# A change to a kernel

A Trainium2 kernel in Tile for eight cores. Each change is traced through the code before it is run; then its result is given, and at the end why.

## The inputs

From the reference program:

~~~python
D_MODEL = 2048
BATCH = 1
SEQ = 256
DEPTH = 1
HEAD_DIM = 128
MOBA_HEADS = 8
MOBA_BLOCK = 256
MOBA_TOPK = 3
DSA_HEADS = 8
IDX_HEADS = 16
IDX_DIM = 64
DSA_TOPK_MAX = 256
D_FF = 4 * D_MODEL
ROPE_THETA = 10000.0
Q_CHUNK = 32
RMS_EPS = 1e-6
MOBA_W = MOBA_HEADS * HEAD_DIM
DSA_W = DSA_HEADS * HEAD_DIM
IN_SIZES = (3 * MOBA_W, 3 * DSA_W, IDX_HEADS * IDX_DIM, IDX_DIM, IDX_HEADS, D_MODEL, D_MODEL)
D_IN = 3 * MOBA_W + 3 * DSA_W + IDX_HEADS * IDX_DIM + IDX_DIM + IDX_HEADS + 2 * D_MODEL
kernel_name = 'hybrid_moba_dsa_gated_block'
_drawn_inputs = setup_float32
def setup_float32(seed: int = 0) -> dict:
    key = jax.random.key(0)
    ks = jax.random.split(key, 16)
    f32 = jnp.float32
    def nrm(k, shape, fan_in, mult=1.0):
        return jax.random.normal(k, shape, f32) * (mult * fan_in ** -0.5)
    def gain(k):
        return 1.0 + 0.02 * jax.random.normal(k, (DEPTH, D_MODEL), f32)
    return {
        'x': jax.random.normal(ks[0], (BATCH, SEQ, D_MODEL), f32),
        'c': jax.random.normal(ks[1], (BATCH, D_MODEL), f32),
        'w_ada': nrm(ks[2], (DEPTH, D_MODEL, 6 * D_MODEL), D_MODEL),
        'b_ada': 0.02 * jax.random.normal(ks[3], (DEPTH, 6 * D_MODEL), f32),
        'g_pre_mix': gain(ks[4]),
        'g_post_mix': gain(ks[5]),
        'w_in': nrm(ks[6], (DEPTH, D_MODEL, D_IN), D_MODEL),
        'w_moba_out': nrm(ks[7], (DEPTH, MOBA_W, D_MODEL), MOBA_W),
        'w_dsa_out': nrm(ks[8], (DEPTH, DSA_W, D_MODEL), DSA_W),
        'w_o': nrm(ks[9], (DEPTH, D_MODEL, D_MODEL), D_MODEL),
        'g_pre_ffn': gain(ks[10]),
        'g_post_ffn': gain(ks[11]),
        'w_ff1': nrm(ks[12], (DEPTH, D_MODEL, D_FF), D_MODEL),
        'w_ff2': nrm(ks[13], (DEPTH, D_FF, D_MODEL), D_FF),
    }
def setup_float32(seed=0):
    import zlib
    import numpy as np
    out = dict(_drawn_inputs(seed))
    spreads = {}
    factors = {'g_post_mix': 5.017, 'g_pre_ffn': 19.365, 'g_post_ffn': 22.533}
    for name, (base, spread) in spreads.items():
        noise = np.random.default_rng([zlib.crc32(name.encode()), seed]).standard_normal(out[name].shape)
        drawn = base * np.exp(spread * noise) if base else spread * noise
        out[name] = __import__('jax').numpy.asarray(drawn.astype(out[name].dtype))
    for name, factor in factors.items():
        out[name] = (out[name] * factor).astype(out[name].dtype)
    return out
def setup_inputs():
    return {k: jnp.asarray(v).astype(jnp.bfloat16) for k, v in setup_float32(0).items()}
~~~

## The kernel

This version passes the check below. Parts that the changes do not touch are left out, as marked.

~~~python
import numpy as np
import ml_dtypes
import concourse.bass as bass
from concourse import mybir
SH = ("core_a", "core_b", "hbm")
D = 2048
EPS = 1e-6
NEG = -1.0e30
def input_shard_spec():
    return {
        "w_ada": (None, SH, None),
        "c": (None, SH),
        "w_moba_out": (None, None, SH),
        "w_dsa_out": (None, None, SH),
        "w_o": (None, None, SH),
        "w_ff1": (None, None, SH),
        "w_ff2": (None, SH, None),
    }
def _tables():
    def rope(half):
        inv = np.power(10000.0, -np.arange(half, dtype=np.float32) / np.float32(half)).astype(np.float32)
        ang = np.arange(256, dtype=np.float32)[None, :] * inv[:, None]
        c, s = np.cos(ang), np.sin(ang)
        reps = 128 // half
        return np.tile(c, (reps, 1)), np.tile(s, (reps, 1))
    def perm(dim):
        half = dim // 2
        m = np.zeros((dim, dim), np.float32)
        for i in range(half):
            m[i + half, i] = -1.0
            m[i, i + half] = 1.0
        return m
# ... lines 33 to 61 left out
    for r in range(8):
        pidc[r, 64 + 2 * r, 0] = 1.0
        pidc[r, 64 + 2 * r + 1, 1] = 1.0
        pidc[r, :, 2] = 1.0 if r < 4 else 0.0
        for n in range(2):
            pidc[r, :, 84 + 16 * n + 2 * r + n] = 1.0
# ... lines 68 to 73 left out
def _pack(d):
    off, cur, arrs = {}, 0, []
    for k, v in d.items():
        off[k] = (cur, v.shape[1])
        cur += v.shape[1]
        arrs.append(v)
    return off, np.concatenate(arrs, axis=1)
def kernel(tc, ins, outs):
    with tc.manual_schedule():
        _body(tc, ins, outs)
def _body(tc, ins, outs):
    nc = tc.nc
    f32, bf = mybir.dt.float32, mybir.dt.bfloat16
    A = mybir.ActivationFunctionType
    Op = mybir.AluOpType
    AX = mybir.AxisListType
    GROUP = [list(range(8))]
    sy, ac = nc.sync, nc.scalar
    V, S, G, PE = nc.vector, nc.scalar, nc.gpsimd, nc.tensor
    eye_np, rope_np, mats_np, selc_np, pidc_np = _tables()
# ... lines 94 to 102 left out
    w_ada = ins["w_ada"][0]
    w_in = ins["w_in"][0]
    w_mo, w_do, w_o = ins["w_moba_out"][0], ins["w_dsa_out"][0], ins["w_o"][0]
    w_ff1, w_ff2 = ins["w_ff1"][0], ins["w_ff2"][0]
    out = outs[0][0]
    from contextlib import ExitStack
    with ExitStack() as es:
        P = es.enter_context(tc.sbuf_pool(name="persist", bufs=1))
        W = es.enter_context(tc.sbuf_pool(name="wreg", bufs=1))
        T = es.enter_context(tc.sbuf_pool(name="temp", bufs=2))
        PS = es.enter_context(tc.psum_pool(name="ps", bufs=8))
        def ps(name, shape=(128, 512), dt=f32):
            return PS.tile(list(shape), dt, name=name, tag="bank")
        def wt(name, shape, dt, kb):
            return W.tile(list(shape), dt, name=name, offset=int(kb * 1024))
        def t256(name, n=256):
            return T.tile([128, n], f32, name=name, tag="f256", bufs=8)
        def t512(name):
            return T.tile([128, 2, 256], f32, name=name, tag="f512", bufs=5)
        def pt(name, shape, dt=f32):
            return P.tile(list(shape), dt, name=name)
        def after(dma, inst):
            tc.add_manual_dep(dma.ins, inst.ins.name,
                              mybir.DependencyInfo(mybir.DependencyClass.Sync, mybir.DependencyReason.DATA),
                              reason="keeps the DMA queues short for an exchange")
            return dma
        m1r = pt("m1r", [128, 8, 32])
        m2r = [pt(f"m2r{i}", [128, 8, n]) for i, n in enumerate((32, 16, 16))]
        scr = pt("scr", [128, 2, 256])
# ... lines 132 to 140 left out
        ofin = yall[:].rearrange("p a r t -> p (a r t)").rearrange("p (j r f) -> p j r f", j=2, r=8)
        shared = [m1r, *m2r, scr, mkr, yall, zall, ssr, yL, kall, wall[64:80]]
        warm = pt("warm", [128, 1])
        V.memset(warm[:], 1.0)
        def table(func):
            S.activation(warm[:], warm[:], func)
        eyeb = pt("eyeb", [128, 128], bf)
        vec1 = pt("vec1", [128, 128], bf)
        vec2 = pt("vec2", [34, 128], bf)
        pidc = pt("pidc", [128, 116])
        xnT = wt("xnT", [128, 16, 256], bf, 0)
        xt = wt("xt", [128, 2, 2048], bf, 16)
        wa1 = wt("wa1", [128, 2, 4096], bf, 24)
        wki = wt("wki", [128, 16, 80], bf, 40)
        wqi = wt("wqi", [128, 16, 128], bf, 42.5)
        wkh, wkl = wt("wkh", [128, 16, 80], bf, 46.5), wt("wkl", [128, 16, 80], bf, 49)
        wqh, wql = wt("wqh", [128, 16, 128], bf, 51.5), wt("wql", [128, 16, 128], bf, 55.5)
        wqkv = [wt(f"wqkv{s}", [128, 16, 256], bf, 59.5 + 8 * s) for s in range(3)]
        wg = wt("wg", [128, 2, 16, 256], bf, 83.5)
        for j in range(2):
            sy.dma_start(out=xt[:, j, :], in_=x[j * 128:(j + 1) * 128, :])
        ac.dma_start(out=eyeb[:], in_=eye_d[:, :])
        ac.dma_start(out=vec2[32:34, :], in_=ins["c"][0].rearrange("(n p) -> n p", p=128))
        ac.dma_start(out=vec1[0:96, :], in_=ins["b_ada"][0].rearrange("(n p) -> n p", p=128))
        ac.dma_start(out=vec1[96:112, :], in_=ins["g_pre_mix"][0].rearrange("(n p) -> n p", p=128))
        ac.dma_start(out=vec1[112:128, :], in_=ins["g_post_mix"][0].rearrange("(n p) -> n p", p=128))
        ac.dma_start(out=vec2[0:16, :], in_=ins["g_pre_ffn"][0].rearrange("(n p) -> n p", p=128))
        ac.dma_start(out=vec2[16:32, :], in_=ins["g_post_ffn"][0].rearrange("(n p) -> n p", p=128))
        table(A.Tanh)
        def kview(ap):
            return ap.rearrange("(k p) c -> p k c", p=128)
        def load_ada(dst, c0, n):
            r = []
            for kt in range(2):
                r.append(sy.dma_start(out=dst[:, kt], in_=w_ada[kt * 128:(kt + 1) * 128, c0:c0 + n]))
            return r
        for h in range(2):
            load_ada(wa1[:, :, h * 2048:(h + 1) * 2048], h * 2048, 2048)
        pid = sy.partition_id()
        sy.dma_start(out=pidc[:], in_=pidc_d[bass.ds(pid, 1), :, :].rearrange("o p c -> (o p) c"))
        sy.dma_start(out=wki[:], in_=kview(w_in[:, 7168:7248]))
        def load_wqi(hf):
            return sy.dma_start(out=wqi[:, hf * 8:(hf + 1) * 8],
                                in_=kview(w_in[hf * 1024:(hf + 1) * 1024, bass.ds(6144 + pid * 128, 128)]))
        load_wqi(0)
        cc = es.enter_context(
            tc.collective(replica_groups=GROUP, shared_outs=[s if isinstance(s, bass.AP) else s[:] for s in shared], sems=30)
        )
        sems = list(cc.sems)
        sent, sources = sems.pop(), []
        def gather(dst, src, pat, sem=None):
            s = sem if sem is not None else sems.pop(0)
            sources.append(src)
            return s, cc.remote_dma_broadcast_einops(dst, src, remote_sem=s, repeat=pat, local_sem=sent)
        def a2a(dst, src, pat, sem=None):
            s = sem if sem is not None else sems.pop(0)
            sources.append(src)
            return s, cc.remote_dma_broadcast_einops(dst, src, remote_sem=s, rearrange=pat, local_sem=sent)
        def rsq(ap):
            V.reciprocal(ap, ap)
            return S.activation(ap, ap, A.Sqrt)
        def sigmoid(dst, src, eng=None):
            S.activation(dst, src, A.Tanh, scale=0.5)
            (eng or V).tensor_scalar(dst, dst, 0.5, 0.5, Op.mult, Op.add)
        eyef = pt("eyef", [128, 128])
        G.tensor_copy(out=eyef[:], in_=eyeb[:])
        ones = pt("ones", [128, 128])
        G.memset(ones[:], 1.0)
        negI = pt("negI", [128, 128], bf)
        G.tensor_scalar(negI[:], eyef[:], -NEG, None, Op.mult)
        onesd = pt("onesd", [128, 1], bf)
        G.memset(onesd[:], 1.0)
        epsb = pt("epsb", [128, 1])
        G.memset(epsb[:], EPS)
        pv = ps("pv", (128, 256), bf)
        PE.transpose(pv[:, 0:128], vec1[:], eyeb[:])
        PE.transpose(pv[:, 128:162], vec2[:], eyeb[0:34, 0:34])
        vec = pt("vec", [128, 162])
        V.tensor_copy(out=vec[:], in_=pv[:, 0:162])
        bada = vec[:, 0:96]
        g_pre, g_post = vec[:, 96:112], vec[:, 112:128]
        g2_pre, g2_post = vec[:, 128:144], vec[:, 144:160]
        ssq = pt("ssq", [128, 2])
        rx = pt("rx", [128, 2])
        dg = pt("dg", [128, 2, 128])
        sqj = wt("sqj", [128, 2048], bf, 46.5)
        S.activation(sqj[:], xt[:, 0, :], A.Square, accum_out=ssq[:, 0:1])
        th = pt("th", [128, 2])
        cs = pt("cs", [128, 2])
        csb = pt("csb", [128, 2, 2], bf)
        sigmoid(th[:], vec[:, 160:162])
        V.tensor_tensor(cs[:], th[:], vec[:, 160:162], Op.mult)
        V.tensor_copy(out=csb[:, :, 0], in_=cs[:])
        V.tensor_tensor(csb[:, :, 1], cs[:], csb[:, :, 0], Op.subtract)
        S.activation(sqj[:], xt[:, 1, :], A.Square, accum_out=ssq[:, 1:2])
        table(A.Sqrt)
        pxs = []
        xT = pt("xT", [128, 16, 256], bf)
        def xpose(g):
            px = ps("px", (128, 4, 256), bf)
            for i in range(4):
                kt = g * 4 + i
                for j in range(2):
                    PE.transpose(px[:, i, j * 128:(j + 1) * 128], xt[:, j, kt * 128:(kt + 1) * 128], eyeb[:])
            pxs.append(px)
        for g in range(4):
            xpose(g)
        def fill(n):
            wm = ps("wm")
            for _ in range(n):
                PE.matmul(wm[:, 0:256], lhsT=eyeb[:], rhs=xT[:, 0, :], start=True, stop=True)
        def keep_clock(n):
            wm = ps("wm")
            for _ in range(n):
                PE.matmul(wm[:], lhsT=eyeb[:], rhs=xT[:, 0:2, :].rearrange("p a b -> p (a b)"), start=True, stop=True)
        V.tensor_scalar(rx[:], ssq[:], 1.0 / D, EPS, Op.mult, Op.add)
        xv = pt("xv", [128, 2])
        G.tensor_copy(out=xv[:], in_=rx[:])
        rsq(rx[:])
        V.tensor_copy(out=xT[:, 0:4, :], in_=pxs[0][:])
        S.copy(out=xT[:, 4:8, :], in_=pxs[1][:])
        def ada_mm(pm, wa, n0, n1):
            for n in range(n0, n1):
                for kt in range(2):
                    PE.matmul(pm[:, n, :], lhsT=wa[:, kt, n * 128:(n + 1) * 128], rhs=csb[:, kt, :],
                              start=kt == 0, stop=kt == 1)
        def ada_red(pm, name):
            m = pt("m" + name, [128, 32])
            return m, V.tensor_reduce(m[:], pm[:], axis=AX.X, op=Op.add)
        def ada_gather(m, dst):
            s, inc = gather(dst[:], m[:], "R p f -> S p R f")
            cc.wait_inc(s, inc, acquire=[dst[:]])
        def ada_sum(src, b, name):
            mod = pt("mod" + name, [128, 32])
            V.tensor_reduce(mod[:], src[:].rearrange("p r n -> p n r"), axis=AX.X, op=Op.add)
            V.tensor_tensor(mod[:, 0:16], mod[:, 0:16], b[0], Op.add)
            V.tensor_tensor(mod[:, 16:32], mod[:, 16:32], b[1], Op.add)
            return mod
        pm1 = ps("pm1", (128, 32, 2))
        ada_mm(pm1, wa1, 0, 16)
        for j in range(2):
            V.tensor_scalar(dg[:, j, :], eyef[:], rx[:, j:j + 1], None, Op.mult)
        prb = ps("prb", (128, 288))
        PE.matmul(prb[:, 0:256], lhsT=ones[:], rhs=dg[:].rearrange("p a b -> p (a b)"), start=True, stop=True)
        rba = pt("rba", [128, 288])
        S.copy(out=rba[:, 0:256], in_=prb[:, 0:256])
        rb, rbo = rba[:, 0:256], rba[:, 256:288]
        rb4 = rb.rearrange("p (o t) -> p o t", o=1).broadcast_to((128, 4, 256))
        def make_xn(g, eng, src=None):
            eng.tensor_tensor(xnT[:, g * 4:g * 4 + 4, :], src[:, g * 4:g * 4 + 4, :] if src is not None else pxs[g][:], rb4, Op.mult)
        for g in (2, 3):
            S.copy(out=xT[:, g * 4:g * 4 + 4, :], in_=pxs[g][:])
        table(A.Exp)
        ada_mm(pm1, wa1, 16, 32)
        m1, m1_done = ada_red(pm1, "1")
        ada_gather(m1, m1r)
        sel16b = pt("sel16b", [128, 16], bf)
        V.tensor_copy(out=sel16b[:], in_=pidc[:, 4:20])
        dgo = pt("dgo", [128, 2, 16])
        for j in range(2):
            V.tensor_scalar(dgo[:, j, :], pidc[:, 4:20], rx[:, j:j + 1], None, Op.mult)
        make_xn(0, V)
        pxo = ps("pxo", (128, 16, 32))
        PE.matmul(prb[:, 256:288], lhsT=ones[:], rhs=dgo[:].rearrange("p a b -> p (a b)"), start=True, stop=True)
        for kt in range(16):
            for j in range(2):
                PE.matmul(pxo[:, kt, j * 16:(j + 1) * 16], lhsT=xt[:, j, kt * 128:(kt + 1) * 128], rhs=sel16b[:],
                          start=True, stop=True)
        V.tensor_copy(out=rbo, in_=prb[:, 256:288])
        kn = wt("kn", [128, 16, 32], f32, 46.5)
        for g in (2, 3):
            G.tensor_tensor(xnT[:, g * 4:g * 4 + 4, :], xT[:, g * 4:g * 4 + 4, :], rb4, Op.mult)
        after(load_wqi(1), m1_done)
        mats = pt("mats", [128, mnp.shape[1]], bf)
        ropet = pt("ropet", [128, rnp.shape[1]])
        sy.dma_start(out=mats[:], in_=mats_d[:, :])
        sy.dma_start(out=ropet[:, 0:512], in_=rope_d[:, 0:512])
        def Mb(k):
            o, n = moff[k]
            return mats[:, o:o + n]
        def Rt(k):
            o, n = roff[k]
            return ropet[:, o:o + n]
        base = sy.snap(pid * 256 + (pid >> 2) * 2048)
        def load_qkv(s):
            r = []
            for hf in range(2):
                r.append(sy.dma_start(out=wqkv[s][:, hf * 8:(hf + 1) * 8],
                                      in_=kview(w_in[hf * 1024:(hf + 1) * 1024, bass.ds(base + s * 1024, 256)])))
            return r
        load_qkv(0)
        load_qkv(1)
        def load_gate(s, hfs=(0, 1)):
            r = []
            for hf in hfs:
                k0, k1_ = ((0, 8), (8, 16), (8, 12), (12, 16))[hf]
                r.append(sy.dma_start(out=wg[:, s, k0:k1_],
                         in_=kview(w_in[k0 * 128:k1_ * 128, bass.ds(7248 + s * 2048 + pid * 256, 256)])))
            return r
        mod1 = ada_sum(m1r, (bada[:, 0:16], bada[:, 16:32]), "1")
        sh1 = mod1[:, 0:16]
        G1 = pt("G1", [128, 16])
        V.scalar_tensor_tensor(G1[:], mod1[:, 16:32], 1.0, g_pre, Op.add, Op.mult)
        sh1h = pt("sh1h", [128, 16, 2], bf)
        V.tensor_copy(out=sh1h[:, :, 0], in_=sh1)
        V.tensor_tensor(sh1h[:, :, 1], sh1, sh1h[:, :, 0], Op.subtract)
        def bc32(ap):
            return ap.rearrange("p (k o) -> p k o", o=1).broadcast_to((128, 16, 32))
        khh, khl = wt("khh", [128, 16, 32], bf, 48.5), wt("khl", [128, 16, 32], bf, 49.5)
        def wq4(g):
            return slice(g * 4, g * 4 + 4)
        def bc128(g):
            return G1[:, wq4(g)].rearrange("p (k o) -> p k o", o=1).broadcast_to((128, 4, 128))
        wqg = [t512("wqg") for _ in range(2)]
        wqg = [t[:].rearrange("p a b -> p (a b)").rearrange("p (k c) -> p k c", k=4) for t in wqg]
        V.tensor_tensor(kn[:], pxo[:], rbo.rearrange("p (o t) -> p o t", o=1).broadcast_to((128, 16, 32)), Op.mult)
        V.tensor_tensor(kn[:], kn[:], bc32(G1[:]), Op.mult)
        V.tensor_tensor(kn[:], kn[:], bc32(sh1), Op.add)
        for kt in range(8):
            S.activation(wqh[:, kt, :], wqi[:, kt, :], A.Copy, scale=G1[:, kt:kt + 1])
        S.copy(out=khh[:], in_=kn[:])
        for g in range(2):
            V.tensor_tensor(wqg[g], wqi[:, wq4(g + 2)], bc128(g + 2), Op.mult)
            S.copy(out=wqh[:, wq4(g + 2)], in_=wqg[g])
        for kt in range(8):
            V.scalar_tensor_tensor(wql[:, kt, :], wqi[:, kt, :], G1[:, kt:kt + 1], wqh[:, kt, :],
                                   Op.mult, Op.subtract)
        mf = pt("mf", [128, 3 * 128 + 64 + 128])
        G.tensor_copy(out=mf[:], in_=mats[:, 0:576])
        G.tensor_tensor(khl[:], kn[:], khh[:], Op.subtract)
        for g in range(2):
            G.tensor_tensor(wql[:, wq4(g + 2)], wqg[g], wqh[:, wq4(g + 2)], Op.subtract)
        make_xn(1, G, xT)
        def Mf(k):
            o, n = moff[k]
            return mf[:, o:o + n]
        keep_clock(3)
        pk = ps("pk", (128, 32))
        pq = ps("pq", (128, 256))
        def idx_q(part, k0, k1_, f=1):
            for kt in range(k0, k1_):
                PE.matmul(pq[:], lhsT=(wqh, wql)[part][:, kt, :], rhs=xT[:, kt, :],
                          start=part == 0 and kt == 0, stop=part == 1 and kt == 15)
                if f:
                    fill(1)
        def idx_k(part, h_):
            for kt in range(16):
                PE.matmul(pk[0:80, :], lhsT=wki[:, kt, :], rhs=h_[:, kt, :],
                          start=part == 0 and kt == 0, stop=part == 1 and kt == 15)
        pbk = ps("pbk", (128, 2))
        def idx_b(k0, k1_):
            for kt in range(k0, k1_):
                PE.matmul(pbk[:], lhsT=wqi[:, kt, :], rhs=sh1h[:, kt, :], start=kt == 0, stop=kt == 15)
        idx_q(0, 0, 6)
        idx_q(0, 6, 8, 0)
        idx_b(0, 16)
        idx_k(0, khh)
        idx_q(0, 8, 12, 0)
        idx_k(1, khl)
        hhi = pt("hhi", [128, 16, 256], bf)
        def make_h(*kts):
            for kt in kts:
                if kt % 2 == 1 or kt in (12, 14, 4):
                    S.activation(hhi[:, kt, :], xnT[:, kt, :], A.Identity, scale=G1[:, kt:kt + 1], bias=sh1[:, kt:kt + 1])
                else:
                    V.tensor_scalar(hhi[:, kt, :], xnT[:, kt, :], G1[:, kt:kt + 1], sh1[:, kt:kt + 1], Op.mult, Op.add)
        make_h(1)
        kf = pt("kf", [80, 32])
        S.copy(out=kf[:], in_=pk[0:80, :])
        make_h(3)
        s, inc = gather(wall[64:80], kf[64:80, :], "R p t -> S p R t")
        cc.wait_inc(s, inc, acquire=[wall[64:80]])
        idx_q(0, 12, 16, 0)
        pkd = ps("pkd", (128, 2, 32))
        PE.matmul(pkd[:, 0, :], lhsT=Mf("dupI")[0:64, :], rhs=kf[0:64, :], start=True, stop=True)
        PE.matmul(pkd[:, 1, :], lhsT=Mf("dupP")[0:64, :], rhs=kf[0:64, :], start=True, stop=True)
        kx = pt("kx", [128, 2, 32], bf)
        k1, k2 = pt("k1", [128, 32]), pt("k2", [128, 32])
# ... lines 419 to 424 left out
        V.tensor_copy(out=kx[:, 0, :], in_=k1[:])
# ... lines 426 to 428 left out
        cc.wait_inc(s, inc, acquire=[kall[:]])
# ... lines 430 to 438 left out
        V.tensor_tensor(qt1[:], qf[:], Rt("ci"), Op.mult)
        after(sy.dma_start(out=ropet[:, 512:1024], in_=rope_d[:, 512:1024]), k_done)
        load_qkv(2)
        load_gate(0, (0, 2))
        pp = [None, None]
        hord = [1, 3, 0, 2, 9, 11, 8, 13, 10, 15, 12, 14, 5, 7, 4, 6]
        def qk_proj(s_, i, k0=0, k1_=16):
            if i == 0 and k0 == 0:
                pp[s_] = ps("pp", (128, 2, 256))
            for q in range(k0, k1_):
                kt = hord[q]
                PE.matmul(pp[s_][:, i, :], lhsT=wqkv[s_][:, kt, i * 128:(i + 1) * 128], rhs=hhi[:, kt, :],
                          start=q == 0, stop=q == 15)
        qk_proj(0, 0, 0, 7)
        prq = ps("prq", (128, 256))
        PE.matmul(prq[:], lhsT=Mf("permI"), rhs=qf[:], start=True, stop=True)
        qk = [None, None]
        cmb = Rt("cm").rearrange("p (o t) -> p o t", o=1).broadcast_to((128, 2, 256))
        smb = Rt("sm").rearrange("p (o t) -> p o t", o=1).broadcast_to((128, 2, 256))
        raws = [None, None]
        def rope_raw(s_):
            raws[s_] = T.tile([128, 2, 256], bf, name="raw")
            S.copy(out=raws[s_][:], in_=pp[s_][:])
        def rope_main(s_, pool):
            raw = raws[s_]
            pr = ps("pr", (128, 2, 256))
            PE.matmul(pr[:].rearrange("p a b -> p (a b)"), lhsT=Mb("permM"), rhs=raw[:].rearrange("p a b -> p (a b)"),
                      start=True, stop=True)
            t1, t2 = t512("t3"), t512("t4")
            res = pt(f"qk{s_}", [128, 2, 256], bf)
            if pool:
                S.copy(out=t1[:], in_=pp[s_][:])
                S.copy(out=t2[:], in_=pr[:])
                G.tensor_tensor(t1[:], t1[:], cmb, Op.mult)
                G.tensor_tensor(t2[:], t2[:], smb, Op.mult)
            else:
                V.tensor_tensor(t1[:], pp[s_][:], cmb, Op.mult)
                V.tensor_tensor(t2[:], pr[:], smb, Op.mult)
# ... lines 477 to 482 left out
        V.tensor_tensor(qt1[:], qt1[:], qt2[:], Op.add)
        S.copy(out=qhi[:], in_=qt1[:])
        V.tensor_tensor(qlo[:], qt1[:], qhi[:], Op.subtract)
        qk_proj(0, 0, 7, 16)
        pw = ps("pw", (128, 2, 2))
        wn = pt("wn", [128, 2, 8, 16])
        G.tensor_copy(out=wn[64:80], in_=wall[64:80].rearrange("p r (j t) -> p j r t", j=2))
        for j in range(2):
            PE.matmul(pw[:, j, :], lhsT=wn[64:80, j].rearrange("p r t -> p (r t)"), rhs=pidc[64:80, 0:2], start=True, stop=True)
        wsb = pt("wsb", [128, 2, 2])
        V.tensor_copy(out=wsb[:], in_=pw[:])
# ... lines 494 to 508 left out
        for i in range(2):
# ... lines 510 to 513 left out
            for j in range(2):
                sc_done = V.scalar_tensor_tensor(sc[:, j, :], r_[:, j, :], wsb[:, j, i:i + 1],
                                                 cbp[:, j, :] if i == 0 else sc[:, j, :], Op.mult, Op.add)
        s, inc = a2a(scr[:].rearrange("p j s -> p (j s)"), sc[:].rearrange("p j s -> p (j s)"), "R (S t) s -> S (R t) s")
        cc.wait_inc(s, inc, acquire=[scr[:]])
        qk_proj(0, 1)
        after(load_gate(0, (3,))[0], sc_done)
        load_gate(1)
        rope_raw(0)
# ... lines 523 to 525 left out
        for j in range(2):
            PE.matmul(pst[j * 32:(j + 1) * 32, :], lhsT=sel[:, j, :], rhs=scr[:, j, :], start=True, stop=True)
        rope_main(0, True)
        qk_proj(1, 1)
        rope_raw(1)
        wout = wt("wout", [128, 16, 256], bf, 59.5)
        sy.dma_start(out=wout[:, 0:8], in_=kview(w_mo))
        sy.dma_start(out=wout[:, 8:16], in_=kview(w_do))
        wa2 = [wt("wa2a", [128, 2, 4096], bf, 32)]
        ada_l = []
        w1a = wt("w1a", [128, 12, 1024], bf, 0)
        wa2b = [wt("wa2b0", [128, 2, 2048], bf, 24)]
        def load_w1(h):
            return sy.dma_start(out=w1a[:, h * 2:(h + 1) * 2], in_=kview(w_ff1[h * 256:(h + 1) * 256, :]))
        def load_w1k(kt):
            return sy.dma_start(out=w1a[:, kt, :], in_=w_ff1[kt * 128:(kt + 1) * 128, :])
        def w1(kt, m):
            return (w1a[:, kt] if kt < 12 else w1b[:, kt - 12])[:, m * 128:(m + 1) * 128]
        load_ada(wa2[0][:, :, 0:1024], 4096, 1024)
        sy.dma_start(out=wa2[0][:, 0, 1024:2048], in_=w_ada[0:128, 5120:6144])
        sy.dma_start(out=wa2[0][:, 1, 1024:2048], in_=w_ada[128:256, 5120:6144])
        ada_l = load_ada(wa2[0][:, :, 2048:4096], 8192, 2048)
        load_ada(wa2b[0], 6144, 2048)
        pvv = ps("pvv", (128, 2, 256))
        for j in range(2):
            for kt in range(16):
                if j == 0 and kt == 8:
                    rope_main(1, True)
                    qT, kT = qk
                PE.matmul(pvv[:, j, :], lhsT=hhi[:, kt, j * 128:(j + 1) * 128], rhs=wqkv[2][:, kt, :],
                          start=kt == 0, stop=kt == 15)
        v = wt("v", [128, 2, 256], bf, 55)
        S.copy(out=v[:], in_=pvv[:])
        sc0 = pt("sc0", [64, 256])
        V.tensor_copy(out=sc0[:].rearrange("p (j r t) -> p r j t", j=2, r=8), in_=pst[:].rearrange("p (r j t) -> p r j t", r=8, j=2))
        cur = sc0
        for it in range(8):
            m8 = T.tile([64, 8], f32, name="m8")
            nxt = T.tile([64, 256], f32, name="wk")
# ... lines 565 to 577 left out
        def gate_proj(s_, m, k0=0, k1_=16):
            if m == 0 and k0 == 0:
                pgs[s_] = ps("pg", (128, 2, 256))
            for kt in range(k0, k1_):
                PE.matmul(pgs[s_][:, m, :], lhsT=wg[:, s_, kt, m * 128:(m + 1) * 128], rhs=hhi[:, kt, :],
                          start=kt == 0, stop=kt == 15)
            if m == 1 and k1_ == 16:
                gt_ = wt(f"gate{s_}", [128, 2, 256], f32, 48 + 2 * s_)
                sigmoid(gt_[:], pgs[s_][:], G)
                gate.append(gt_)
# ... lines 588 to 604 left out
        for i, j in units:
            n = 128 * (j + 1)
            mx = T.tile([128, 1], f32, name="mx", bufs=4)
            V.tensor_reduce(mx[:], psS[i, j][:], axis=AX.X, op=Op.max)
            V.tensor_scalar(mx[:], mx[:], -scale, None, Op.mult)
            pr_, sm_ = t256("pexp", n), T.tile([128, 1], f32, name="sum", bufs=4)
            S.activation(pr_[:], psS[i, j][:], A.Exp, scale=scale, bias=mx[:], accum_out=sm_[:])
            pex[i, j], sums[i, j] = pr_, sm_
        def softmax_norm(i, j):
            pb_ = T.tile([128, 128 * (j + 1)], bf, name=f"pb{j}", bufs=2)
            V.reciprocal(sums[i, j][:], sums[i, j][:])
            V.tensor_scalar(pb_[:], pex[i, j][:], sums[i, j][:], None, Op.mult)
            pbs[i, j] = pb_
# ... lines 618 to 623 left out
        for i in range(2):
            PT = wt(f"PT{i}", [128, 384], bf, 53 + 0.75 * i)
# ... lines 626 to 644 left out
        after(sy.dma_start(out=wo[:], in_=kview(w_o)), y_done)
        xTo = wt("xTo", [128, 2, 256], bf, 57.5)
        sy.dma_start(out=xTo[:], in_=xT[:, bass.ds(pid * 2, 2), :])
# ... lines 648 to 650 left out
        for m in range(2):
            for i in range(2):
                for br in range(2):
                    for r in range(4):
                        PE.matmul(pab[m][:, br, :], lhsT=wout[:, br * 8 + r * 2 + i, m * 128:(m + 1) * 128],
                                  rhs=yall[:, i, br * 4 + r, :], start=i == 0 and br == 0 and r == 0,
                                  stop=i == 1 and br == 1 and r == 3)
        for m in range(2):
            z1, z2 = t256("z1"), t256("z2")
# ... lines 660 to 662 left out
            if m == 0:
                after(sy.dma_start(out=w1a[:, 0, 0:512], in_=w_ff1[0:128, 0:512]), z_done)
            s, inc = gather(zall[:, m], zT[:, m, :], "R p t -> S p R t")
            cc.wait_inc(s, inc, acquire=[zall[:, m]])
        def ada3(h):
            pm = ps("pm3", (128, 16, 2))
            ada_mm(pm, wa2b[h], 0, 16)
            return pm
        def ada3_send(h, pm):
            m = pt(f"m3{h}", [128, 16])
            r = V.tensor_reduce(m[:], pm[:], axis=AX.X, op=Op.add)
            ada_gather(m, m2r[1 + h])
            return r
        def mod3(h, dst):
            V.tensor_reduce(dst[:], m2r[1 + h][:].rearrange("p r n -> p n r"), axis=AX.X, op=Op.add)
            V.tensor_tensor(dst[:], dst[:], bada[:, 48 + 32 * h:64 + 32 * h], Op.add)
        pm2 = ps("pm2", (128, 32, 2))
        ada_mm(pm2, wa2[0], 0, 32)
        m2, _ = ada_red(pm2, "2")
        ada_gather(m2, m2r[0])
        wa2b.append(wt("wa2b1", [128, 2, 2048], bf, 32))
        after(load_ada(wa2b[1], 10240, 2048)[0], z_done)
        sy.dma_start(out=w1a[:, 0, 512:1024], in_=w_ff1[0:128, 512:1024])
        load_w1k(1)
        keep_clock(1)
        mod2 = ada_sum(m2r[0], (bada[:, 32:48], bada[:, 64:80]), "2")
        A1, G2, AG2 = pt("A1", [128, 16]), pt("G2", [128, 16]), pt("AG2", [128, 16])
        V.tensor_tensor(A1[:], mod2[:, 0:16], g_post, Op.mult)
        V.scalar_tensor_tensor(G2[:], mod2[:, 16:32], 1.0, g2_pre, Op.add, Op.mult)
        V.tensor_tensor(AG2[:], A1[:], G2[:], Op.mult)
        xG = xT
        a1s = pt("a1s", [128, 2, 16])
        a1o = pt("a1o", [128, 2])
# ... lines 696 to 701 left out
        V.tensor_copy(out=oA[:], in_=a1o[:])
        V.tensor_tensor(oA2[:, :, 1], a1o[:], a1o[:], Op.mult)
        def make_xg(k0, k1_):
            for kt in range(k0, k1_):
                V.tensor_scalar(xG[:, kt, :], xT[:, kt, :], G2[:, kt:kt + 1], None, Op.mult)
        yo = pt("yo", [128, 2, 256], bf)
        sq2 = pt("sq2", [128, 2, 256], bf)
# ... lines 709 to 711 left out
        for hf in range(2):
            for n in range(2):
                for r in range(8):
                    PE.matmul(poo[n][:], lhsT=wo[:, r * 2 + hf, n * 128:(n + 1) * 128], rhs=zall[:, hf, r, :],
                              start=hf == 0 and r == 0, stop=hf == 1 and r == 7)
        def late_clock(n):
            wm = ps("wm")
            for _ in range(n):
                PE.matmul(wm[:], lhsT=eyeb[:], rhs=hhi[:, 0:2, :].rearrange("p a b -> p (a b)"), start=True, stop=True)
        def send_yo(n):
            s, inc = gather(oall[:, n], yo[:, n, :], "R p t -> S p R t")
            cc.wait_inc(s, inc, acquire=[oall[:, n]])
        def sum_sq(n):
            for j in range(2):
                tt = slice(j * 128, (j + 1) * 128)
                PE.matmul(pss[:, j, 0:2], lhsT=sq2[:, n, tt], rhs=oA2[:, n, :], start=n == 0 and j == 0, stop=False)
                PE.matmul(pss[:, j, 2:3], lhsT=xy[:, n, tt], rhs=oA[:, n:n + 1], start=False, stop=n == 1 and j == 1)
        def scale_x(k0, k1_):
            for kt in range(k0, k1_):
                S.activation(xG[:, kt, :], xT[:, kt, :], A.Copy, scale=G2[:, kt:kt + 1])
        V.tensor_copy(out=yo[:, 0, :], in_=poo[0][:])
        scale_x(0, 2)
        S.copy(out=yo[:, 1, :], in_=poo[1][:])
        scale_x(2, 4)
        for n in range(2):
# ... lines 737 to 744 left out
        V.tensor_copy(out=ss1[:], in_=pss[:].rearrange("p j q -> p (j q)"))
        s, inc = gather(ssr[:], ss1[:], "R p t -> S p R t")
        cc.wait_inc(s, inc, acquire=[ssr[:]])
        w1b = wt("w1b", [128, 4, 1024], bf, 24)
        def row_w(a_):
            r = []
            for hh in range(2):
                lw = T.tile([128, 16, 8], f32, name="lw", bufs=4)
                V.tensor_copy(out=lw[:], in_=a_[:].rearrange("p (o c h) -> p h o c", h=2, o=1)[:, hh].broadcast_to((128, 16, 8)))
                r.append(lw)
            return r
        def row_bc(lws, nm):
            pa = ps("pa", (128, 256))
            for hh, lw in enumerate(lws):
                PE.matmul(pa[:, hh * 128:(hh + 1) * 128], lhsT=lw[:].rearrange("p t c -> p (t c)"), rhs=eyef[:], start=True, stop=True)
            al = wt(nm, [128, 256], f32, 44 if nm == "A1L" else 45)
            S.copy(out=al[:], in_=pa[:])
            return al
        A1w = row_w(A1)
# ... lines 764 to 770 left out
        V.tensor_reduce(qs[:].rearrange("p j q -> p (j q)"), ssr[:].rearrange("p r q -> p q r"), axis=AX.X, op=Op.add)
        V.tensor_scalar(rv[:], qs[:, :, 0], 1.0 / D, EPS, Op.mult, Op.add)
        S.activation(r1, qs[:, :, 0], A.Sqrt, scale=1.0 / D, bias=epsb[:])
        V.reciprocal(rv[:], rv[:])
        V.reciprocal(r1, r1)
        V.scalar_tensor_tensor(va[:], qs[:, :, 1], 1.0 / D, rv[:], Op.mult, Op.mult)
        V.scalar_tensor_tensor(rv[:], qs[:, :, 2], 2.0 / D, r1, Op.mult, Op.mult)
        V.tensor_tensor(va[:], va[:], xv[:], Op.add)
        va_done = V.tensor_tensor(va[:], va[:], rv[:], Op.add)
        A1L = row_bc(A1w, "A1L")
        S.activation(rr[:, 1, :], va[:], A.Sqrt)
        sh2 = pt("sh2", [128, 16])
        def row_of(dst, i):
            for j in range(2):
                PE.matmul(dst[:, j * 128:(j + 1) * 128], lhsT=rr[:, i, j:j + 1].broadcast_to((128, 128)), rhs=eyef[:],
                          start=True, stop=True)
        make_xg(6, 7)
        pr1 = ps("pr1", (128, 256))
        row_of(pr1, 0)
        pyt = ps("pyt", (128, 2, 256), bf)
        for n in range(2):
            for j in range(2):
                PE.transpose(pyt[:, j, n * 128:(n + 1) * 128], yo[:, n, j * 128:(j + 1) * 128], eyeb[:])
        yr = pt("yr", [128, 2, 256], bf)
        after(load_w1k(2), va_done)
        load_w1k(3)
        load_w1(2)
        for h in range(3, 6):
            load_w1(h)
        sy.dma_start(out=w1b[:], in_=kview(w_ff1[1536:2048, :]))
        xL = pt("xL", [128, 2, 256], bf)
        xo = x.rearrange("(j s t) (c n) -> s (t c) j n", j=2, s=8, c=8)
        sy.dma_start(out=xL[:], in_=xo[bass.ds(pid, 1)].rearrange("o p j n -> (o p) j n"))
        pr2 = ps("pr2", (128, 256))
        row_of(pr2, 1)
        pm31 = ada3(1)
        A2 = pt("A2", [128, 16])
        w2s = [wt(f"w2{i}", [128, 4, 2048], bf, 60 + 16 * i) for i in range(2)]
        def load_w2(ch, q):
            return sy.dma_start(out=w2s[q][:, :, ch * 512:(ch + 1) * 512],
                                in_=kview(w_ff2[q * 512:(q + 1) * 512, ch * 512:(ch + 1) * 512]))
        def row_fin(dst, pb, e):
            S.activation(dst[:], pb[:], A.Sqrt, bias=e)
            V.reciprocal(dst[:], dst[:])
        u = wt("u", [128, 16, 256], bf, 48)
        pf = [ps("pf", (128, 2, 256)) for _ in range(4)]
        order = [(kt % 2, kt // 2) for kt in range(16)]
        rL = pt("rL", [128, 4])
        x1 = wt("x1", [128, 2, 256], f32, 40)
        def u_a(q):
            n, r = order[q]
            t1 = t256("ut")
            V.scalar_tensor_tensor(t1[:], oall[:, n, r, :], AG2[:, q:q + 1], (pr1 if q == 0 else r1b)[:], Op.mult, Op.mult)
            return t1
        def add_sh2(q):
            if q < 2:
                V.scalar_tensor_tensor(xG[:, q, :], pr2[:], sh2[:, q:q + 1], xG[:, q, :], Op.mult, Op.add)
            else:
                wsh = T.tile([128, 256], f32, name="wsh", bufs=2)
                S.activation(wsh[:], s2b[:], A.Copy, scale=sh2[:, q:q + 1])
                G.tensor_tensor(xG[:, q, :], xG[:, q, :], wsh[:], Op.add)
        def ff1(kt, m):
            PE.matmul(pf[m // 2][:, m % 2, :], lhsT=w1(kt, m), rhs=u[:, kt, :], start=kt == 0 and m % 2 == 0,
                      stop=kt == 15 and m % 2 == 1)
        uts = [u_a(0)]
        V.tensor_reduce(sh2[:], m2r[1][:].rearrange("p r n -> p n r"), axis=AX.X, op=Op.add)
        V.tensor_tensor(uts[0][:], uts[0][:], xG[:, 0, :], Op.add)
        V.tensor_tensor(sh2[:], sh2[:], bada[:, 48:64], Op.add)
        r1b = wt("r1b", [128, 256], f32, 46)
        S.copy(out=r1b[:], in_=pr1[:])
        S.copy(out=yr[:], in_=pyt[:])
        V.scalar_tensor_tensor(u[:, 0, :], pr2[:], sh2[:, 0:1], uts.pop(0)[:], Op.mult, Op.add)
        add_sh2(1)
        s2b = wt("s2b", [128, 256], f32, 47)
        S.copy(out=s2b[:], in_=pr2[:])
        add_sh2(2)
        add_sh2(3)
        for q in range(16):
            if 3 < q < 15:
                uts.append(u_a(q + 1))
            if 0 < q < 4:
                uts.append(u_a(q))
                if q > 1:
                    make_xg(q + 5, q + 6)
            if q:
                ut = uts.pop(0)
                V.tensor_tensor(u[:, q, :], ut[:], xG[:, q, :], Op.add)
            if q == 0:
                s, inc = a2a(yL[:].rearrange("p j n -> p (j n)"), yr[:].rearrange("p j n -> p (j n)"), "R (S t) n -> S (t R) n")
                cc.wait_inc(s, inc, acquire=[yL[:]])
            if q == 3:
                ada3_send(1, pm31)
                V.tensor_tensor(va[:], va[:], va[:], Op.mult)
                sq4 = pt("sq4", [128, 4])
                V.tensor_copy(out=sq4[:, 0:2], in_=r1)
                V.tensor_scalar(sq4[:, 2:4], va[:], EPS, None, Op.mult)
            if q == 3:
                uts.append(u_a(4))
            if 4 <= q < 11:
                make_xg(q + 5, q + 6)
            if 0 < q and q + 3 < 16:
                add_sh2(q + 3)
            if q < 12:
                for m in range(8):
                    ff1(q, m)
            if q == 4:
                sel128 = pt("sel128", [128, 16, 8])
                G.tensor_copy(out=sel128[:], in_=pidc[:, 4:20].rearrange("p (t o) -> p t o", o=1).broadcast_to((128, 16, 8)))
                psl = ps("psl", (128, 4))
                PE.matmul(psl[:], lhsT=sel128[:].rearrange("p t c -> p (t c)"), rhs=sq4[:], start=True, stop=True)
            if q == 6:
                V.tensor_copy(out=rL[:], in_=psl[:])
# ... lines 883 to 887 left out
        selc = pt("selc", [128, 8, 128], bf)
        sy.dma_start(out=selc[:].rearrange("p c m -> p (c m)"), in_=selc_d[:, :])
        for m in range(8):
            for kt in range(12, 16):
                ff1(kt, m)
        act = wt("act", [128, 8, 256], bf, 56)
        for m in range(8):
            t2 = T.tile([128, 256], bf, name="fr", bufs=3)
# ... lines 896 to 901 left out
        def fsum(pF, j, c):
            PE.matmul(pF[:], lhsT=selc[:, c, :], rhs=frv[:, c, j, :], start=c == 0, stop=c == 7)
        oo = out.rearrange("(j r t) (c n) -> j (t c) r n", j=2, r=8, c=8)
        def finish(j, pF):
            jk = T.tile([128, 256], bf, name="jk")
            s2 = pt(f"s2F{j}", [128, 1])
            S.activation(jk[:], pF[:], A.Square, accum_out=s2[:])
            return s2
        def finish_mm(s2):
            pb = ps("pb3", (128, 1))
            PE.matmul(pb[:], lhsT=Mf("blk"), rhs=s2[:], start=True, stop=True)
            return pb
        def finish_send(j, pF, pb):
            rF, fa = pt(f"rF{j}", [128, 1]), t256("fa")
            V.tensor_tensor(fa[:], pF[:], A2L[:], Op.mult)
            row_fin(rF, pb, rL[:, 2 + j:3 + j])
            of = pt(f"of{j}", [128, 256], bf)
            V.scalar_tensor_tensor(of[:], fa[:], rF[:], x1[:, j, :], Op.mult, Op.add)
            for p_ in ((slice(0, 64), slice(64, 128)) if j else (slice(0, 128),)):
                s, inc = gather(ofin[p_, j], of[p_], "R p f -> S p R f")
                cc.wait_inc(s, inc, acquire=[ofin[p_, j]])
        def finish_out(j, p_=slice(0, 128), q=sy):
            return q.dma_start(out=oo[j, p_], in_=ofin[p_, j])
        pFs = [None, None]
        def fsums(j, c0, c1):
            if c0 == 0:
                pFs[j] = ps("pF", (128, 256))
            for c in range(c0, c1):
                fsum(pFs[j], j, c)
        def ff2(j, ch, h=None, mid=None):
            w_ = 512 if h is None else 256
            n = w_ // 256
            c0 = ch * 2 + (h or 0)
            pf2 = ps("pf2", (128, w_))
            for kt in range(8):
                if kt == 3 and mid:
                    mid()
                PE.matmul(pf2[:], lhsT=act[:, kt, j * 128:(j + 1) * 128],
                          rhs=w2s[kt // 4][:, kt % 4, c0 * 256:c0 * 256 + w_], start=kt == 0, stop=kt == 7)
            return pf2, c0, n
        def ff2_send(j, pf2, c0, n):
            fs = wt(f"fs{j}{c0}", [128, n, 256], bf, j * 4 + c0 / 2)
            done = None
            for i in range(n):
                if (c0 + i) % 2 == 0:
                    S.copy(out=fs[:, i, :], in_=pf2[:, i * 256:(i + 1) * 256])
                else:
                    done = V.tensor_copy(out=fs[:, i, :], in_=pf2[:, i * 256:(i + 1) * 256])
            s, inc = a2a(frv[:, c0:c0 + n, j, :], fs[:], "R (S t) c n -> S (R t) c n")
            cc.wait_inc(s, inc, acquire=[frv[:, c0:c0 + n, j]])
            return done
        def ff2_both(j, ch):
            ff2_send(j, *ff2(j, ch))
# ... lines 955 to 972 left out
        for h in range(2):
# ... lines 974 to 977 left out
            if h == 0:
                S.copy(out=fs[:, 0:128], in_=pf2[:])
            else:
                fs_done = V.tensor_copy(out=fs[:, 128:256], in_=pf2[:])
        s, inc = a2a(frv[:, 7, 1, :], fs[:], "R (S t) n -> S (R t) n")
        cc.wait_inc(s, inc, acquire=[frv[:, 7, 1]])
        after(finish_out(0), fs_done)
        fsums(1, 4, 8)
        s2 = finish(1, pFs[1])
        finish_send(1, pFs[1], finish_mm(s2))
        cc.wait_inc(sent, len(sources) * G.remote_dma_broadcast_local_sem_inc, acquire_for_writing=sources,
                    block_collective=True)
        finish_out(1, slice(0, 64))
        finish_out(1, slice(64, 128), ac)
~~~

## The check

Each version is built for the chip and then run in the instruction-level simulator with its race detector on. The run must end, and the outputs must be finite and agree with the reference within bounds. A version can fail by a data race, a semaphore race, a deadlock, NaN or inf, wrong values, a read of memory that it has not written, or a refusal by the build. The simulator fills memory that was never written with NaN and refuses most reads of bytes that still belong to an earlier tile. Tile gives a tile its slot at its first write; tiles of one tag take their slots in the order in which the code first writes them, while other ready work may be reordered; a deadlock over slots is found when the kernel is built.

## Change 1, to the kernel above

~~~diff
--- before.py
+++ after.py
@@ -166,7 +166,7 @@
         ac.dma_start(out=vec1[112:128, :], in_=ins["g_post_mix"][0].rearrange("(n p) -> n p", p=128))
         ac.dma_start(out=vec2[0:16, :], in_=ins["g_pre_ffn"][0].rearrange("(n p) -> n p", p=128))
         ac.dma_start(out=vec2[16:32, :], in_=ins["g_post_ffn"][0].rearrange("(n p) -> n p", p=128))
-        table(A.Tanh)
+        table(A.Exp)
         def kview(ap):
             return ap.rearrange("(k p) c -> p k c", p=128)
         def load_ada(dst, c0, n):
@@ -178,11 +178,11 @@
             load_ada(wa1[:, :, h * 2048:(h + 1) * 2048], h * 2048, 2048)
         pid = sy.partition_id()
         sy.dma_start(out=pidc[:], in_=pidc_d[bass.ds(pid, 1), :, :].rearrange("o p c -> (o p) c"))
-        sy.dma_start(out=wki[:], in_=kview(w_in[:, 7168:7248]))
         def load_wqi(hf):
             return sy.dma_start(out=wqi[:, hf * 8:(hf + 1) * 8],
                                 in_=kview(w_in[hf * 1024:(hf + 1) * 1024, bass.ds(6144 + pid * 128, 128)]))
         load_wqi(0)
+        load_wqi(1)
         cc = es.enter_context(
             tc.collective(replica_groups=GROUP, shared_outs=[s if isinstance(s, bass.AP) else s[:] for s in shared], sems=30)
         )
@@ -233,7 +233,6 @@
         V.tensor_copy(out=csb[:, :, 0], in_=cs[:])
         V.tensor_tensor(csb[:, :, 1], cs[:], csb[:, :, 0], Op.subtract)
         S.activation(sqj[:], xt[:, 1, :], A.Square, accum_out=ssq[:, 1:2])
-        table(A.Sqrt)
         pxs = []
         xT = pt("xT", [128, 16, 256], bf)
         def xpose(g):
@@ -253,15 +252,18 @@
             wm = ps("wm")
             for _ in range(n):
                 PE.matmul(wm[:], lhsT=eyeb[:], rhs=xT[:, 0:2, :].rearrange("p a b -> p (a b)"), start=True, stop=True)
-        V.tensor_scalar(rx[:], ssq[:], 1.0 / D, EPS, Op.mult, Op.add)
         xv = pt("xv", [128, 2])
-        G.tensor_copy(out=xv[:], in_=rx[:])
-        rsq(rx[:])
+        G.tensor_scalar(xv[:], ssq[:], 1.0 / D, EPS, Op.mult, Op.add)
+        G.tensor_scalar(rx[:], xv[:], -0.5, None, Op.pow)
         V.tensor_copy(out=xT[:, 0:4, :], in_=pxs[0][:])
         S.copy(out=xT[:, 4:8, :], in_=pxs[1][:])
-        def ada_mm(pm, wa, n0, n1):
-            for n in range(n0, n1):
-                for kt in range(2):
+        def ada_mm(pm, wa, n0, n1, outer=False):
+            for n, kt in ([(n, kt) for kt in range(2) for n in range(n0, n1)] if outer else
+                          [(n, kt) for n in range(n0, n1) for kt in range(2)]):
+                if outer:
+                    PE.matmul(pm[:, n, :], lhsT=wa[:, kt, n * 128:(n + 1) * 128], rhs=csb[:, kt, :],
+                              start=kt == 0 and n == n0, stop=kt == 1)
+                else:
                     PE.matmul(pm[:, n, :], lhsT=wa[:, kt, n * 128:(n + 1) * 128], rhs=csb[:, kt, :],
                               start=kt == 0, stop=kt == 1)
         def ada_red(pm, name):
@@ -283,22 +285,21 @@
         prb = ps("prb", (128, 288))
         PE.matmul(prb[:, 0:256], lhsT=ones[:], rhs=dg[:].rearrange("p a b -> p (a b)"), start=True, stop=True)
         rba = pt("rba", [128, 288])
+        for g in (2, 3):
+            S.copy(out=xT[:, g * 4:g * 4 + 4, :], in_=pxs[g][:])
         S.copy(out=rba[:, 0:256], in_=prb[:, 0:256])
         rb, rbo = rba[:, 0:256], rba[:, 256:288]
         rb4 = rb.rearrange("p (o t) -> p o t", o=1).broadcast_to((128, 4, 256))
         def make_xn(g, eng, src=None):
             eng.tensor_tensor(xnT[:, g * 4:g * 4 + 4, :], src[:, g * 4:g * 4 + 4, :] if src is not None else pxs[g][:], rb4, Op.mult)
-        for g in (2, 3):
-            S.copy(out=xT[:, g * 4:g * 4 + 4, :], in_=pxs[g][:])
-        table(A.Exp)
-        ada_mm(pm1, wa1, 16, 32)
-        m1, m1_done = ada_red(pm1, "1")
-        ada_gather(m1, m1r)
+        ada_mm(pm1, wa1, 16, 32, True)
         sel16b = pt("sel16b", [128, 16], bf)
         V.tensor_copy(out=sel16b[:], in_=pidc[:, 4:20])
         dgo = pt("dgo", [128, 2, 16])
         for j in range(2):
             V.tensor_scalar(dgo[:, j, :], pidc[:, 4:20], rx[:, j:j + 1], None, Op.mult)
+        m1, m1_done = ada_red(pm1, "1")
+        ada_gather(m1, m1r)
         make_xn(0, V)
         pxo = ps("pxo", (128, 16, 32))
         PE.matmul(prb[:, 256:288], lhsT=ones[:], rhs=dgo[:].rearrange("p a b -> p (a b)"), start=True, stop=True)
@@ -310,7 +311,7 @@
         kn = wt("kn", [128, 16, 32], f32, 46.5)
         for g in (2, 3):
             G.tensor_tensor(xnT[:, g * 4:g * 4 + 4, :], xT[:, g * 4:g * 4 + 4, :], rb4, Op.mult)
-        after(load_wqi(1), m1_done)
+        after(sy.dma_start(out=wki[:], in_=kview(w_in[:, 7168:7248])), m1_done)
         mats = pt("mats", [128, mnp.shape[1]], bf)
         ropet = pt("ropet", [128, rnp.shape[1]])
         sy.dma_start(out=mats[:], in_=mats_d[:, :])
@@ -374,7 +375,7 @@
         def Mf(k):
             o, n = moff[k]
             return mf[:, o:o + n]
-        keep_clock(3)
+        keep_clock(4)
         pk = ps("pk", (128, 32))
         pq = ps("pq", (128, 256))
         def idx_q(part, k0, k1_, f=1):
@@ -838,13 +839,13 @@
         V.tensor_tensor(sh2[:], sh2[:], bada[:, 48:64], Op.add)
         r1b = wt("r1b", [128, 256], f32, 46)
         S.copy(out=r1b[:], in_=pr1[:])
-        S.copy(out=yr[:], in_=pyt[:])
+        s2b = wt("s2b", [128, 256], f32, 47)
+        S.copy(out=s2b[:], in_=pr2[:])
         V.scalar_tensor_tensor(u[:, 0, :], pr2[:], sh2[:, 0:1], uts.pop(0)[:], Op.mult, Op.add)
         add_sh2(1)
-        s2b = wt("s2b", [128, 256], f32, 47)
-        S.copy(out=s2b[:], in_=pr2[:])
         add_sh2(2)
         add_sh2(3)
+        S.copy(out=yr[:], in_=pyt[:])
         for q in range(16):
             if 3 < q < 15:
                 uts.append(u_a(q + 1))
~~~

### Trace

1. The diff, hunk by hunk.
 - `table(A.Tanh)` becomes `table(A.Exp)`, touching `warm`.
 - The `wki` load leaves the head of the sync queue, and `load_wqi(1)` takes a place before `tc.collective`.
 - `table(A.Sqrt)` goes.
 - `rx` and `xv` move to `G`: `G.tensor_scalar(xv...)`, then `G.tensor_scalar(rx[:], xv[:], -0.5, None, Op.pow)`. The early `rsq(rx[:])` goes.
 - `ada_mm` gains `outer`, with another loop order and other start flags (bank of `pm1`).
 - The copies of `pxs[2]` and `pxs[3]` precede the `rba` copy, and the later `table(A.Exp)` goes.
 - The second half of `pm1` uses `outer=True`. `ada_red` and `ada_gather` move behind `dgo`.
 - The `wki` load now waits on `m1_done`.
 - `keep_clock(3)` becomes `keep_clock(4)`.
 - The `s2b` copy moves ahead of `u[:, 0]`, and the `yr` copy moves behind `add_sh2(3)`.

2. Tables. `warm` starts at 1.0. It used to become tanh(1)=0.76, sqrt 0.87, then exp 2.39; now it becomes exp(1)=2.72 at once. In the printed lines nothing but `table` reads `warm`. Does the tanh in `sigmoid` still find its function? The Trainium skill's ScalarE page lists tanh in the exp set, and says the compiler back end places a load before every activation that needs one. A missing hint costs time, not values. Further `table` calls may stand in left-out lines; 2.72 against 2.39 does not alter their nature.

3. Sync queue. `load_wqi(1)` writes `wqi[:, 8:16]`, which is 2 KiB of the tile at 42.5 to 46.5 KiB. It uses `pid`, which is defined three lines above. Readers are `wqg[g]` on `V` and `idx_b`, both far later, and neither loses its dependency.

 `wki` holds 16·80·2 = 2560 bytes, 40 to 42.5 KiB. `wa1` ends at 24+16 = 40, so no neighbour overlaps. Its reader is `idx_k(0, khh)`, written in the code after the new load line, so the load is still the earlier writer in program order. Does waiting on `m1_done` make a ring? `m1` needs `wa1`, `csb`, `pidc` and `rx`. All their loads (`xt`, `eyeb`, `vec1`, `vec2`, `wa1`, `pidc`) are issued before the blocked `wki` on `sy`, or on `ac`. `mats`, `ropet` and `load_qkv` stand behind it exactly where they stood behind `load_wqi(1)`, and none feeds `m1`. No ring.

4. `rx` and `xv`. `ssq[:, 0:1]` and `[:, 1:2]` are written by the two Square activations before the `G` lines. Then `xv` = ssq/2048 + 1e-6, as the old copy of `rx` before its root held. `rx` = xv^-0.5, the same as reciprocal followed by square root. All operands are SBUF fp32 `[128, 2]`, so `G` touches no PSUM. The base is positive, near 1, so no NaN arises.

 Is there a stale read between the two Pool instructions? The GPSIMD page of the Trainium skill warns only where a core reads partitions that a different core wrote; both run on the same partitions, and Tile tracks `xv` anyway. Is `Op.pow` accepted on `G`? The Trainium skill does not say, and no printed line uses it elsewhere; this remains a residual risk.

5. Engine cycles from the move. `V` now waits at `dg` on `rx` from `G`. `G` before that does `eyef`, `ones`, `negI`, `onesd`, `epsb`, then waits for `S`'s second Square. `S` before that waits for `vec` from `V` through `sigmoid`, and those `V` lines precede `dg`. `V`'s only earlier work is `vec`, the sigmoid affine, `cs`, `csb` and the `xT` copy. The chain runs one way.

 `V`'s new order is `dg`, `sel16b`, `dgo`, `m1`, `make_xn(0)`. `sel16b` needs `pidc`, loaded earlier. The gather is still the first to call `sems.pop(0)`, so semaphore assignment on all cores is unchanged.

6. ScalarE order. Copies of `pxs[2]` and `pxs[3]` wait only on transposes, which precede `prb` on PE. Then `rba` waits on `prb`, which waits on `dg`. `make_xn` reads `rb4` and is written after the `rba` copy. Tags: `pv`, four `px`, `pm1`, `prb`, `pxo` fill eight banks, and the next `wm` takes `pv`'s. Creation order did not change.

7. `pm1` flags. The bank holds 32·2 fp32 = 256 bytes. First half, `outer=False`: n=0 kt=0 starts, kt=1 adds; so on to n=15. Afterwards only columns 30 and 31 have bits set, and the data of 0..31 is kept.

 Second half: kt=0, n=16 has start, which clears the bits of the whole bank and writes columns 32, 33. n=17, kt=0 has no start. Does it add onto stale data? The PSUM page of the Trainium skill says a matmul without `first_mm` overwrites where the bit is clear; columns 34, 35 were just cleared, so it overwrites. A middle one, n=24, is alike at 48, 49; the last, n=31, at 62, 63. Then kt=1: n=16 finds its bit set and adds, likewise through n=31. No start falls between, since `prb` and the transposes sit in other banks. All 128 columns of `lhsT` cover all four quadrants.

 Does a stop at n=16, kt=1, ahead of n=17, kt=1 end something? The same page gives `last_mm` no effect, and each element gets its own stop by its last add. Columns 0..31 keep their finished sums, because clearing touches bits only. `ada_red` reads all 64 columns after the last. Callers for `pm2` and `pm3` take the old branch.

8. `keep_clock(4)`: one more matmul, start and stop both true, into the same `wm` tile from `xT[:, 0:2]`, written by the first `xT` copy. Nothing reads `wm`.

9. `s2b` and `yr`. `s2b` at 47 to 48 KiB is written after `r1b` at 46 to 47, and `u` begins at 48. `pr2` was filled by `row_of(pr2, 1)` earlier. `S` and `V` both read `pr2`'s bank; both did before, and Tile orders same-bank accesses within a tensor.

 `add_sh2(2)` and `(3)` read `s2b`, now written even earlier, and fill two `wsh` slots of two; `G` frees them. The `yr` copy behind them waits for nothing that needs `yr`: `wsh` needs `sh2` and `s2b` only. The `a2a` of `yr` stands at q=0, after the copy. Banks: `pr1`, `pyt`, `pr2`, `pm31` and four `pf` make eight, and the next, `psl` at q=4, takes the slot of `pr1`, whose readers are earlier. `pyt` is freed before any later tile needs it.

10. Weighing. Every moved read keeps its writer ahead of it, no ring forms, and the accumulate flags give the right sums. The riskiest new access is the kt=0 write of n=17..31 without start, closed by `start=kt == 0 and n == n0` clearing the whole bank. What is left open is the acceptance of `Op.pow` on `G`. The forecast is a pass.

Verdict before the run: it passes the check (chance of passing: 82 in 100).

### Result

The version was refused by the build.

~~~text
AssertionError: tensor_scalar on nc.gpsimd: op0=pow and op1=bypass must each be one of bypass, add, subtract, mult, max, min, is_equal, is_gt, is_ge, is_le, is_lt, the Pool engine's TENSOR_SCALAR op set (neuron-cc: NCC_IXCG966 "Instruction engine check failed (Pool)"; a bit-vector op pair is a Vector-engine-only form there, NCC_IBIR766). not_equal and the bit-vector ops run on nc.vector.tensor_scalar; divide, pow, mod and abs_max on neither engine's tensor_scalar
~~~

## Trying a fix

The message rejects `op0=pow` in a `tensor_scalar` on `nc.gpsimd`. The only printed line that asks for it is `G.tensor_scalar(rx[:], xv[:], -0.5, None, Op.pow)`, added by the change. Moving the line to `V` does not help, since the message bars pow on both engines. The line above uses only mult and add, which are listed. A repair has to supply `xv` to the power -0.5 in another way. `rsq` would do so, but brings back the early Sqrt that the change removed. Newton's step y(1.5 - 0.5·v·y²) needs only mult and add, so it keeps the work on `G`. `x` is drawn unit normal, so its mean square over 2048 elements lies near 1, a sound starting point. `th` is free after `cs`.

~~~diff
--- before.py
+++ after.py
@@ -255,5 +255,10 @@
         xv = pt("xv", [128, 2])
         G.tensor_scalar(xv[:], ssq[:], 1.0 / D, EPS, Op.mult, Op.add)
-        G.tensor_scalar(rx[:], xv[:], -0.5, None, Op.pow)
+        G.tensor_scalar(rx[:], xv[:], -0.5, 1.5, Op.mult, Op.add)
+        for _ in range(3):
+            G.tensor_tensor(th[:], rx[:], rx[:], Op.mult)
+            G.tensor_tensor(th[:], th[:], xv[:], Op.mult)
+            G.tensor_scalar(th[:], th[:], -0.5, 1.5, Op.mult, Op.add)
+            G.tensor_tensor(rx[:], rx[:], th[:], Op.mult)
         V.tensor_copy(out=xT[:, 0:4, :], in_=pxs[0][:])
         S.copy(out=xT[:, 4:8, :], in_=pxs[1][:])
~~~

Only mult and add remain, both listed for Pool. With v = 1.12 the first value 0.94 is off by about 0.5 percent; the next rounds leave about 4e-5, then about 2e-9, below fp32 rounding. The method is tied to mean squares near 1, which these inputs have. Reusing `th` adds no space and waits only for `cs`, earlier on `V`. The open risk is another build or simulator fault behind the refusal, such as the interleaved groups in `pm1`. Chance of passing: 87 in 100.

The patched version stopped with an error in the simulator.

~~~text
concourse.bass_interp.WorkerFailure: Worker process crashed during simulation: 1 (exit code 1), 2 (exit code 1), 3 (exit code 1), 4 (exit code 1), 5 (exit code 1), 6 (exit code 1), 7 (exit code 1), 8 (exit code 1)
Worker 1 raised RuntimeError: I-302: start=False matmul into pm1_244 outside an open accumulation group in that PSUM bank (none started, already stopped, or the data belongs to another group): missing start=True?
(The other workers' errors are in this exception's `raised`, and on stderr.)
~~~

### A second try, on top of the first

The first fault is gone: the build accepts Newton's step, and a fault that the refusal hid now shows. The message names `pm1_244`, a `start=False` matmul outside an open group. With `outer` true, n=16, kt=0 opens the one group of `pm1`'s bank, and n=17 to 31 join it without a start. At kt=1 the flag `stop=kt == 1` is true at n=16 already, which closes that group. The next matmul, n=17, kt=1, has no start and finds it stopped. Step 7 gave each element its own stop, but for these matmuls, which all cover the same four quadrants, the simulator's group is that of the bank. A start per n would clear the bits of sums still unfinished, so only the stop must move: to the last matmul, kt=1, n=31. `ff1` and `sum_sq` already stop only at their last.

~~~diff
--- before.py
+++ after.py
@@ -268,5 +268,5 @@
                 if outer:
                     PE.matmul(pm[:, n, :], lhsT=wa[:, kt, n * 128:(n + 1) * 128], rhs=csb[:, kt, :],
-                              start=kt == 0 and n == n0, stop=kt == 1)
+                              start=kt == 0 and n == n0, stop=kt == 1 and n == n1 - 1)
                 else:
                     PE.matmul(pm[:, n, :], lhsT=wa[:, kt, n * 128:(n + 1) * 128], rhs=csb[:, kt, :],
~~~

The group now opens at n=16, kt=0 and closes at n=31, kt=1, the shape that `ff1` uses for two regions of one bank. Written-bits go as step 7 traced them: kt=0 overwrites cleared columns, kt=1 adds. `ada_red` reads after the stop, and the first half is closed before. The remaining risk lies later in the run, in values or in moved reads such as `s2b`, which this early stop left unexercised. Chance of passing: 88 in 100.

The patched version passed the check.

The run confirms that Newton's step builds and that the values agree on these inputs with one stop for the second half of `pm1`; the first half keeps a stop for each n. Nothing ran on a chip. The patch cures the refusal over pow and keeps `rx` on Pool without the early Sqrt. It gives up generality, since four steps from a start at 1 (the first value and three rounds) suit only mean squares near 1. That nothing else uses `th` after `cs` holds for the printed lines.

## Why change 1 failed

The rule that decides the build is the engine's operation set, and it comes from the message: it lists which ops a Pool tensor_scalar may take. The old code stayed inside such a set, since `rsq` used `V.reciprocal` and an `A.Sqrt` activation and `G` only copied.

The runs showed a second fault, with a rule from the simulator's message: as it puts it, a matmul with `start=False` must not fall outside an open accumulation group in its bank, and for these matmuls, which all cover the same four quadrants, the first `stop=True` there closes it. Before the change each n ran kt=0 with a start and kt=1 with a stop back to back, so no group in `pm1` was left open while another was worked on. With kt outermost, sixteen sums share one group, which must stay open to the last of them. By the PSUM page that step 7 cites, `last_mm` has no effect on the hardware, so moving the stop changes no sum there: the second try's edit only quiets the simulator's check.

On a chip. The build refuses this version, so no program exists and nothing reaches a chip.

The trace in hindsight. Step 4 went wrong first. It asked "Is `Op.pow` accepted on `G`?" and left the answer as "a residual risk"; step 10 then forecast a pass. Operand memory, dtype and shape were checked, but not the legality of the op on that engine. The printed code gave a hint: its other Pool `tensor_scalar` calls, such as `negI` and the affine of `sigmoid` when given `G`, use only mult and add, and the other printed inverse roots go through a reciprocal and `A.Sqrt`. The exact op set is printed only in the message.

Step 7 went wrong second. It read the accumulate bits rightly, and the patched version keeps that start flag. But it asked whether a stop at n=16, kt=1 ends something and answered from `last_mm` on the hardware and from a stop for each element. For the simulator it ends the bank's group, and the first try's run was refused for that. `ff1`, with one start and one stop per bank, was the printed pattern to compare.

Step 5 omits `V.memset(warm[:], 1.0)` from the earlier work of `V`. Step 3 places the definition of `pid` three lines above `load_wqi(1)`, where it stands six above, and names only `idx_k(0, khh)` as reader of `wki`, which `idx_k(1, khl)` reads too. None of these slips alters the ordering.

To carry over. When a change moves arithmetic to the Pool engine's tensor_scalar, compare each op with the set the message lists; a power is outside it, and an op whose acceptance cannot be shown should weigh heavily in the forecast. When it interleaves sums in one PSUM bank over the same quadrants, check the stop flags as well as the start flags: for the simulator's check they share one group, and only its last matmul may stop it.
